# A change to a kernel

A Trainium2 kernel in raw Bass. Each change is traced through the code before it is run; then its result is given, and at the end why.

## The inputs

From the reference program:

~~~python
D_MODEL = 2048
BATCH = 1
SEQ = 256
DEPTH = 1
MIX_WIDTH = D_MODEL
RWKV_WIDTH = MIX_WIDTH // 2
RWKV_HEAD_DIM = 64
RWKV_HEADS = RWKV_WIDTH // RWKV_HEAD_DIM
DECAY_LORA = max(32, int(round(1.8 * RWKV_WIDTH ** 0.5 / 32)) * 32)
AAA_LORA = max(32, int(round(1.8 * RWKV_WIDTH ** 0.5 / 32)) * 32)
GATE_LORA = max(32, int(round(0.6 * RWKV_WIDTH ** 0.8 / 32)) * 32)
RWKV_COLS = 3 * RWKV_WIDTH + DECAY_LORA + AAA_LORA + GATE_LORA
DIFF_WIDTH = MIX_WIDTH - RWKV_WIDTH
DIFF_HEAD_DIM = 64
DIFF_V_DIM = 2 * DIFF_HEAD_DIM
DIFF_HEADS = DIFF_WIDTH // DIFF_V_DIM
DIFF_COLS = 3 * DIFF_WIDTH
IN_COLS = RWKV_COLS + DIFF_COLS
D_FF = 4 * D_MODEL
ROPE_THETA = 10000.0
Q_BLOCK = 128
LN_EPS = 1e-5
RWKV_GN_EPS = 64e-5
SUBLN_EPS = 1e-5
DEEPNORM_ALPHA = (2 * DEPTH) ** 0.25
DEEPNORM_BETA = (8 * DEPTH) ** -0.25
kernel_name = "hymba_rwkv7_diffattn_deepnorm"
~~~

The reference program's inputs, by name, type and shape:

~~~text
x: float32 [1, 256, 2048]
positions: int32 [1, 256]
w_in: float32 [1, 2048, 6432]
mu_shift: float32 [1, 3360]
rwkv_w0: float32 [1, 1024]
rwkv_w_up: float32 [1, 64, 1024]
rwkv_a0: float32 [1, 1024]
rwkv_a_up: float32 [1, 64, 1024]
rwkv_g_up: float32 [1, 160, 1024]
rwkv_k_k: float32 [1, 1024]
rwkv_k_a: float32 [1, 1024]
rwkv_r_k: float32 [1, 16, 64]
rwkv_gn_gain: float32 [1, 1024]
rwkv_gn_bias: float32 [1, 1024]
diff_lambda_q1: float32 [1, 64]
diff_lambda_k1: float32 [1, 64]
diff_lambda_q2: float32 [1, 64]
diff_lambda_k2: float32 [1, 64]
diff_subln_gain: float32 [1, 128]
w_out: float32 [1, 2048, 2048]
ln1_gain: float32 [1, 2048]
ln1_bias: float32 [1, 2048]
w_ff1: float32 [1, 2048, 8192]
w_ff2: float32 [1, 8192, 2048]
ln2_gain: float32 [1, 2048]
ln2_bias: float32 [1, 2048]
~~~

## The kernel

This version passes the check below. Parts that the changes do not touch are left out, as marked.

~~~python
import math
from contextlib import ExitStack
import numpy as np
import concourse.bass as bass
from concourse import mybir
ALU = mybir.AluOpType
ACT = mybir.ActivationFunctionType
F32 = mybir.dt.float32
F32R = mybir.dt.float32r
I32 = mybir.dt.int32
AX_X = mybir.AxisListType.X
P = 128
D = 2048
S = 256
TT_ = S // P
DFF = 4 * D
RW = D // 2
HD = 64
NB = RW // P
DH = 8
KT = D // P
C = 64
# ... lines 23 to 30 left out
UNITS = 32
# ... lines 32 to 44 left out
V_MU, V_KK, V_KA, V_RK, V_A0, V_GG, V_GB, V_SG, V_INVF, V_SIGN, V_GNEPS, V_SUBEPS, V_LNEPS = (
    0, 27, 35, 43, 51, 59, 67, 75, 76, 77, 78, 79, 80)
V_IN = 81
# ... lines 48 to 56 stand in the diff
def shape_constants():
    p, q = np.arange(P)[:, None], np.arange(P)[None, :]
    same = p // C == q // C
    out = np.zeros((P, C_ALL), np.float32)
    out[:, C_SU:C_SU + P] = same & (p < q)
# ... lines 62 to 73 stand in the diff
    out[:C, C_SUMW + 14] = 1.0
    out[C:, C_SUMW + 15] = 1.0
    out[:, C_SUMW + 30 + 7] = 1.0
    for b in range(NB):
        at = C_SEL + b * P
        out[2 * b, at:at + C] = 1.0
        out[2 * b + 1, at + C:at + P] = 1.0
        out[b, at + NB * P:at + NB * P + P] = 1.0
    return out
def build(nc, t):
    ctx = ExitStack()
    with ctx:
        BASE, SL_BYTES = 16512, 8192
        SMALL = BASE + 25 * SL_BYTES
        def at(name, slot, shape, dtype=F32, byte=0):
            return nc.alloc_sbuf_tensor_at(name, shape, dtype, offset=BASE + slot * SL_BYTES + byte)
# ... lines 90 to 101 left out
        kr = at("kr", 14, [P, NB, TT_, 2, P])
        e2 = at("e2", 16, [P, NB, S])
        bt = at("bt", 17, [P, NB, S])
        krv = at("krv", 18, [P, 3 * NB, S])
        ki = at("ki", 21, [P, NB, S])
        qk = at("qk", 22, [P, 2 * DH, S])
        xstage = at("xstage", 22, [P, KT, S])
        vd = at("vd", 24, [P, TT_, RW])
# ... lines 110 to 118 left out
        amask = at("amask", 0, [P, 3 * P])
        sm = at("sm", 0, [P, 2, 3 * P], byte=2048)
        pr = at("pr", 0, [P, 2, 3 * P], byte=5120)
        att = at("att", 1, [P, 3 * P])
        attT = at("attT", 1, [P, 3 * P], byte=1536)
        lamv = at("lamv", 1, [P, 4, HD], byte=3072)
# ... lines 125 to 138 stand in the diff
        z1 = at("z1", 22, [P, NB, TT_, P])
# ... lines 140 to 147 stand in the diff
        yf = at("yf", 20, [P, NB, S])
        gup = at("gup", 10, [P, 2, RW])
        gsq = at("gsq", 24, [P, NB, S])
        xres = at("xres", 22, [P, TT_, D])
# ... lines 152 to 156 left out
        cst = small("cst", 0, [P, C_SMALL])
# ... lines 158 to 164 left out
        mx = small("mx", 1944, [P, 2, 4])
        nmx = small("nmx", 1952, [P, 2, 4])
        sums = small("sums", 1960, [P, 2, 4])
        coef = small("coef", 1968, [P, 2, 4])
        lam = small("lam", 1976, [P, 4])
        stats = [small("stats0", 1984, [P, 4, 6]), small("stats1", 1944, [P, 4, 6])]
        moments = [small("moments0", 2008, [P, 4]), small("moments1", 1968, [P, 4])]
        ps = ctx.enter_context(nc.psum_tensor("ps", [P, 8, 512], F32))
# ... lines 173 to 190 left out
        s_rk, s_bon, s_kk, s_pl = sem("bonus_terms"), sem("bonus_sums"), sem("kk_ready"), sem("pool_step")
# ... lines 192 to 195 left out
        s_sc, s_smd, s_exp, s_at, s_atc, s_o, s_oc = (
            sem("scores_ready"), sem("masked_scores_ready"), sem("probs_ready"), sem("attention_transposed"),
            sem("attention_T_copied"), sem("head_out"), sem("head_out_copied"))
        s_attn, s_attd = sem("attention_ready"), sem("attention_step")
        s_osq, s_oss, s_ord, s_ydn = (
            sem("out_squares"), sem("out_sums"), sem("out_inverses"), sem("diff_out_ready"))
        s_init, s_px, s_xm, s_ptx, s_upd = (
# ... lines 203 to 205 left out
        s_kb, s_kbm, s_z1p, s_z1 = sem("kb_products"), sem("kb_masked"), sem("z1_products"), sem("z1_ready")
# ... lines 207 to 210 left out
        s_y, s_yc = sem("y_products"), sem("y_copied")
# ... lines 212 to 229 left out
        def over(ap, n):
            return ap.unsqueeze(1).broadcast_to([ap.shape[0], n, ap.shape[1]])
        def f(ap):
# ... lines 233 to 257 stand in the diff
            return slice(HD * hp, HD * hp + HD)
        def tok(a):
            return slice(P * a, P * a + P)
        @block.sync
        def _(sp):
            def slab(n, k, src):
                if not (isinstance(n, int) and n < NST):
                    sp.wait_ge(s_lo, n - (NST - 1))
                sp.dma_start(stage[k % NST][:, :], src).then_inc(s_stage[k % NST], 16)
# ... lines 267 to 277 left out
            sp.dma_start(vec[:, 0:V_IN], t["vecs"]).then_inc(s_vecl, 16)
            slab(2, 2, t["w_in"][2])
            sp.dma_start(wup[:, :], t["w_up"]).then_inc(s_lup, 16)
            sp.dma_start(aup[64:128, :], t["a_up"]).then_inc(s_lup, 16)
            sp.dma_start(cst[:, :], t["consts"][:, 0:C_SMALL]).then_inc(s_cst, 16)
            slab(3, 3, t["w_in"][3])
            sp.dma_start(posi[:, :], t["positions"].partition_broadcast(P)).then_inc(s_pos, 16)
            slabs(4, 0, (G_OUT - 4) // 4, t["w_in"][4:, :, :])
            for g in range(G_OUT // 4 * 4, G_OUT):
                slab(g, g, t["w_in"][g])
            sp.wait_ge(s_lo, G_OUT)
# ... lines 289 to 300 stand in the diff
            sp.wait_ge(s_sp, 2 * (NC - 1))
            sp.dma_start(gup[:, :, :], t["g_up"]).then_inc(s_gup, 16)
            sp.wait_ge(s_ydn, 4)
            for g in range(G_OUT, G_OUT + 4):
                slab(g, g, t["w_out"][g - G_OUT])
            sp.wait_ge(s_y, 4)
            sp.dma_start(xres[:, :, :], t["x"].rearrange("(a p) d -> p a d", p=P)).then_inc(s_xres, 16)
            sp.dma_start(gain1[:, :], t["ln1_gain"].partition_broadcast(P)).then_inc(s_ln1c, 16)
            sp.dma_start(bias1[:, :], t["ln1_bias"].partition_broadcast(P)).then_inc(s_ln1c, 16)
            slabs(G_OUT + 4, 0, KT // 4 - 1, t["w_out"][4:, :, :])
            slabs(G_FF1, 0, N_FF1 // 2, t["w_ff1"])
            sp.dma_start(gain2[:, :], t["ln2_gain"].partition_broadcast(P)).then_inc(s_ln2c, 16)
            sp.dma_start(bias2[:, :], t["ln2_bias"].partition_broadcast(P)).then_inc(s_ln2c, 16)
# ... lines 314 to 321 left out
        def _(pe):
            def mm(out, lhsT, rhs, start=True, stop=True):
                return pe.matmul(out, lhsT, rhs, start=start, stop=stop, skip_group_check=True)
# ... lines 325 to 369 left out
            for n in range(2 * NB):
                b, bk = n % NB, 4 + n % 4
# ... lines 372 to 382 left out
            with pe.Fori(0, NB // 4) as i:
                for jj in range(2):
                    for c in range(PER):
# ... lines 386 to 391 left out
                        if c == 2:
                            pe.wait_ge(s_rk, i * 2 + (jj + 1))
                            mm(ps[:, 6 + jj, :], BD, rkt_[:, :, :]).then_inc(s_bon, 1)
            for m in range(2):
                pe.wait_ge(s_free, 2 + N_MIX - 1 + m)
                for s in range(4):
# ... lines 398 to 400 left out
                    for j in range(4):
                        k = 4 * s + j
                        for a in range(TT_):
                            acc = ps[:, 2 * m + a, :]
                            cols = slice(512 * j, 512 * j + 512)
                            mm(acc, acthi[:, k, tok(a)], whi[w][:, cols], start=(k == 0), stop=False)
# ... lines 407 to 463 stand in the diff
                pe.wait_ge(s_sumw, 16)
                for h in range(DH):
                    last = mm(ps[0:DH, 6, 0:S], sumw[:, 37 - h:45 - h], osq[:, h, :], start=(h == 0), stop=(h == DH - 1))
                last.then_inc(s_oss, 1)
            def head_spread(p):
# ... lines 469 to 471 left out
                if p >= 2:
                    pe.wait_ge(s_ydn, p - 1)
# ... lines 474 to 478 left out
            pe.wait_ge(s_pl, 4 * NB // 2)
            level_x(0)
            for n in range(len(STEPS)):
# ... lines 482 to 488 stand in the diff
                src = [lambda b: krv[:, 2 * NB + b, :], lambda b: bt[:, b, :], lambda b: ki[:, b, :]][n // 4]
                if n >= 6:
                    pe.wait_ge(s_trc, n - 5)
                for b2 in range(2):
                    for a in range(TT_):
# ... lines 494 to 519 stand in the diff
                rw = slice(cb, cb + C)
                if c:
                    for G in range(2):
                        pe.wait_ge(s_st, 2 * (c - 1) + G + 1)
                        for j in range(4):
                            b = 4 * G + j
                            last = mm(ps[rw, 3 * G, P * j:P * j + P], kr[:, b, a, 0, rw], st[c][:, b, :])
                        last.then_inc(s_ks, 1)
                for G in range(2):
                    if c:
                        pe.wait_ge(s_zc, 2 * (c - 1) + G + 1)
                    if c:
                        pe.wait_ge(s_uc, 2 * (c - 1) + G + 1)
                    for j in range(4):
# ... lines 534 to 540 stand in the diff
                    break
                for G in range(2):
                    pe.wait_ge(s_uc, 2 * c + G + 1)
                    for j in range(4):
                        b = 4 * G + j
                        o = ps[:, 3 * G + 2, P * j:P * j + P]
                        mm(o, ktm[rw, b, a, :], vtm[rw, b, a, :], stop=False)
# ... lines 548 to 569 stand in the diff
                mm(ps[:, g, :], BD, yf[:, 2 * g:2 * g + 2, :]).then_inc(s_mean, 1)
            def square_sums(g):
                if g == 0:
# ... lines 573 to 583 left out
            def gate(g):
                for j in range(2):
                    b = 2 * g + j
                    for q in range(2):
                        last = mm(ps[:, 4 + g, S * j:S * j + S], gup[:, q, P * b:P * b + P], sg[q][:, :],
                                  start=(q == 0), stop=(q == 1))
                last.then_inc(s_gate, 1)
            pe.wait_ge(s_uc, 2 * NC)
            read_out(0)
            read_out(1)
            mean(0)
            read_out(2)
            mean(1)
            read_out(3)
            mean(2)
            square_sums(0)
            pe.wait_ge(s_gup, 16)
            gate(0)
            mean(3)
            square_sums(1)
# ... lines 604 to 655 left out
        def _(act):
            def A(out, in_, func, **kw):
                return act.activation(out, in_, func, **kw)
# ... lines 659 to 690 left out
            for n in range(2 * NB):
                b, bk = n % NB, 4 + n % 4
# ... lines 693 to 736 left out
            for m in range(2):
# ... lines 738 to 741 left out
                act.wait_ge(s_used, g + 4)
                act.wait_ge(s_rotd, N_QK)
                for a in range(TT_):
# ... lines 745 to 752 stand in the diff
                        last = A(pr[:, c, o:o + P * (a + 1)], sm[:, c, o:o + P * (a + 1)], ACT.Exp,
# ... lines 754 to 764 stand in the diff
            for n in range(12):
                act.wait_ge(s_tr, n + 1)
                dst = (vtm, btm, ktm)[n // 4]
                j = n % 4
# ... lines 769 to 777 stand in the diff
                    act.wait_ge(s_u, 2 * c + G + 1)
                    A(um[cb:cb + C, 4 * G:4 * G + 4, a, :],
# ... lines 780 to 786 stand in the diff
            copied(0)
            copied(1)
            squared(0)
# ... lines 790 to 798 left out
            act.wait_ge(s_ydn, 4)
            A(shi[0][:, :], yt[:, 0, :], ACT.Copy).then_inc(s_ahi, 1)
# ... lines 801 to 853 left out
        def _(dve):
            TTn, TS, STT = dve.tensor_tensor, dve.tensor_scalar, dve.scalar_tensor_tensor
# ... lines 856 to 912 left out
            with dve.Fori(0, NB // 4) as i:
                for jj in range(2):
                    def pair(x, o=0):
                        return x[:, bass.ds(i * 4 + (2 * jj + o), 2), :]
# ... lines 917 to 919 left out
                    for c in range(PER):
                        m, k0 = PER * jj + c, G_MIX + 2 * (PER * jj + c)
                        p0 = 2 * (m % 2)
                        if c == 1:
                            for fb in range(2):
                                b = i * 4 + (2 * jj + fb)
# ... lines 926 to 931 stand in the diff
                            dve.wait_ge(s_ew, E + 2)
                            dve.wait_ge(s_free, i * (2 * PER) + (PER * jj + 4))
                            for fb in range(2):
                                last = STT(rkt_[:, fb, :], one(krv, fb, NB), vcol(V_RK, i * 4 + (2 * jj + fb)),
                                           one(ki, fb), ALU.mult, ALU.mult)
# ... lines 937 to 940 left out
                        if c == 2:
                            dve.wait_ge(s_nrm, i * 2 + (jj + 1))
                            TS(inv[:, :, :], inv[:, :, :], 1e-12, None, ALU.max).then_inc(s_ew, 1)
                            dve.wait_ge(s_ew, E + 3)
                            dve.reciprocal(inv[:, 0, :], inv[:, 0, :]).then_inc(s_ew, 1)
# ... lines 946 to 964 left out
                        else:
# ... lines 966 to 968 left out
                            TTn(out, ps[:, p0:p0 + 2, 0:S], over(cosb[:, :], 2), ALU.mult).then_inc(s_free, 1)
                            TTn(rot[:, :, :], rot[:, :, :], over(sinb[:, :], 2), ALU.mult).then_inc(s_rotm, 1)
                            dve.wait_ge(s_rotm, i * 4 + (n + 1))
                            dve.wait_ge(s_free, i * (2 * PER) + (m + 3))
                            TTn(out, out, rot[:, :, :], ALU.add).then_inc(s_rotd, 1)
# ... lines 974 to 976 left out
            for j in range(2):
                dve.tensor_tensor_reduce(lamt[:, j, :], lamv[:, 2 * j, :], lamv[:, 2 * j + 1, :], 1.0, 0.0,
                                         ALU.mult, ALU.add, lam[:, j:j + 1]).then_inc(s_lamd, 1)
            dve.wait_ge(s_lame, 1)
            TTn(lam[:, 2:3], lam[:, 1:2], lam[:, 0:1], ALU.subtract).then_inc(s_lamd, 1)
            dve.wait_ge(s_lamd, 3)
# ... lines 983 to 1063 stand in the diff
                dve.wait_ge(s_spr, p + 1)
                y = yt[:, 2 * p:2 * p + 2, :]
                STT(y, y, col(V_G08), ps[:, 6 + p % 2, :].rearrange("p (h q) -> p h q", h=2), ALU.mult, ALU.mult
                    ).then_inc(s_ydn, 1)
            dve.wait_ge(s_gm, 3)
            dve.wait_ge(s_z1, 4)
            for c in range(NC):
                a, cb = c // 2, C * (c % 2)
                if c:
                    for G in range(2):
                        dve.wait_ge(s_ks, 2 * (c - 1) + G + 1)
# ... lines 1075 to 1132 left out
            def link(ins):
                nonlocal chain
                chain += 1
                ins.then_inc(s_lnk, 1)
                dve.wait_ge(s_lnk, chain)
# ... lines 1138 to 1203 left out
        def _(pool):
            PT = pool.tensor_tensor
            with pool.Fori(0, NB // 2) as j:
                def pair(x):
                    return x[:, bass.ds(j * 2, 2), :]
                kk, bb, kb_, e = pair(krv), pair(bt), pair(ki), pair(e2)
                kt = kr[:, bass.ds(j * 2, 2), :, 0, :]
                pool.wait_ge(s_kk, j + 1)
                PT(bb, bb, kk, ALU.mult).then_inc(s_pl, 1)
                PT(kt, kt, kk.rearrange("p b (a q) -> p b a q", a=TT_), ALU.mult).then_inc(s_pl, 1)
# ... lines 1214 to 1226 stand in the diff
                if c == 2:
                    pool.wait_ge(s_upd, updates(len(STEPS) - 1))
                PT(gm[c][:, :, :], over(BD, NB), gam[:, :, c:c + 1].broadcast_to([P, NB, P]), ALU.mult
                   ).then_inc(s_gm, 1)
            pool.wait_ge(s_hi, G_OUT + 1)
            PT(wlo[G_OUT % NHL][:, :], stage[G_OUT % NST][:, :], f(whi[G_OUT % NHL][:, :]), ALU.subtract
# ... lines 1233 to 1249 left out
def layout(inputs):
# ... lines 1251 to 1265 left out
    vecs = np.concatenate([
# ... lines 1267 to 1271 left out
        np.tile(inv_freq, 4).reshape(P, 1).astype(np.float32),
        np.tile(np.repeat(np.array([-1.0, 1.0], np.float32), 32), 2).reshape(P, 1),
        np.full((P, 1), GN_EPS, np.float32), np.full((P, 1), SUB_EPS, np.float32),
        np.full((P, 1), LN_EPS, np.float32)], axis=1)
# ... lines 1276 to 1301 left out
~~~

## The check

Each version is built for the chip and then run in the instruction-level simulator with its race detector on. The run must end, and the outputs must be finite and agree with the reference within bounds. A version can fail by a data race, a semaphore race, a deadlock, NaN or inf, wrong values, a read of memory that it has not written, or a refusal by the build. The simulator fills memory that was never written with NaN and refuses most reads of bytes that still belong to an earlier tile.

## Change 1, to the kernel above

~~~diff
--- before.py
+++ after.py
@@ -48,9 +48,11 @@
 V_OMMU, V_OMKA, V_G08 = 81, 108, 116
 V_ALL = 120
 C_SU, C_IU, C_ID, C_BD = 0, P, 2 * P, 3 * P
-C_SMALL = 4 * P
-C_LEV, C_M1T = C_SMALL, C_SMALL + 6 * P
-C_ATT = C_M1T + 128
+C_CSU, C_CIU, C_CID = 4 * P, 4 * P + C, 4 * P + 2 * C
+C_SMALL = 4 * P + 3 * C
+N_LEV = 7
+C_LEV = C_SMALL
+C_ATT = C_LEV + N_LEV * C
 C_SUMW = C_ATT + 384
 C_SEL = C_SUMW + 48
 C_ALL = C_SEL + 2 * NB * P
@@ -62,12 +64,17 @@
     out[:, C_IU:C_IU + P] = same & (p <= q)
     out[:, C_ID:C_ID + P] = p == q
     out[:, C_BD:C_BD + P] = same
+    r, e = p % C, np.arange(C)[None, :]
+    out[:, C_CSU:C_CSU + C] = r < e
+    out[:, C_CIU:C_CIU + C] = r <= e
+    out[:, C_CID:C_CID + C] = r == e
     for n in range(6):
         m = 1 << n
-        lev = (p // (2 * m) == q // (2 * m)) & (p // m % 2 == 1) & (q // m % 2 == 0)
-        out[:, C_LEV + n * P:C_LEV + (n + 1) * P] = lev
+        lower = (r // (2 * m) == e // (2 * m)) & (r // m % 2 == 1) & (e // m % 2 == 0)
+        upper = (r // (2 * m) == e // (2 * m)) & (r // m % 2 == 0) & (e // m % 2 == 1)
+        out[:, C_LEV + n * C:C_LEV + (n + 1) * C] = lower if n == 0 else lower | (r == e)
         if n == 0:
-            out[:, C_M1T:C_M1T + P] = lev.T
+            out[:, C_LEV + 6 * C:C_LEV + 7 * C] = upper
     causal = np.where(q > p, NEG, 0.0)
     out[:, C_ATT:C_ATT + P] = causal
     out[:, C_ATT + 2 * P:C_ATT + 3 * P] = causal
@@ -125,14 +132,14 @@
         lamt = at("lamt", 1, [P, 2, HD], byte=4096)
         osq = at("osq", 2, [P, DH, S])
         oinv = at("oinv", 1, [DH, S], byte=4608)
-        levc = at("levc", 3, [P, 7, P])
+        levc = at("levc", 3, [P, N_LEV, C])
         sumw = at("sumw", 3, [P, 48], byte=3584)
         sel8 = at("sel8", 3, [DH, DH, P], byte=4096)
-        AT = at("AT", 8, [P, 16, P])
-        TM = at("TM", 9, [P, 16, P])
-        XM = at("XM", 10, [P, 16, P])
-        TTh = [at("TTh0", 18, [P, 16, P]), at("TTh1", 16, [P, 16, P])]
-        kbt = [at(f"kbt{i}", 8, [P, 8, P], byte=4096 * i) for i in range(2)]
+        AT = at("AT", 18, [P, UNITS, C])
+        TM = at("TM", 13, [P, UNITS, C])
+        XM = at("XM", 10, [P, UNITS, C])
+        TT = at("TT", 16, [P, UNITS, C])
+        kbt = at("kbt", 8, [P, UNITS, C])
         vtm = at("vtm", 9, [P, NB, TT_, P])
         btm = at("btm", 10, [P, NB, TT_, P])
         ktm = at("ktm", 24, [P, NB, TT_, P])
@@ -140,8 +147,8 @@
         um = at("um", 23, [P, NB, TT_, P])
         st = [None, at("st1", 8, [P, NB, P]), at("st2", 8, [P, NB, P], byte=4096), at("st3", 11, [P, NB, P])]
         gm = [at("gm0", 20, [P, NB, P]), at("gm1", 20, [P, NB, P], byte=4096), at("gm2", 11, [P, NB, P], byte=4096)]
-        rbt = at("rbt", 4, [P, UNITS, P])
-        rkt = at("rkt", 6, [P, UNITS, P])
+        rbt = at("rbt", 4, [P, UNITS, C])
+        rkt = at("rkt", 6, [P, UNITS, C])
         sel16 = at("sel16", 21, [2 * NB, NB, P])
         ginv = at("ginv", 21, [2 * NB, S], byte=4096)
         sumg = at("sumg", 21, [P, 32], byte=5120)
@@ -233,25 +240,31 @@
             return ap.bitcast(F32)
         SU, IU, ID = cst[:, C_SU:C_SU + P], cst[:, C_IU:C_IU + P], cst[:, C_ID:C_ID + P]
         BD = cst[:, C_BD:C_BD + P]
+        CSU, CIU, CID = (cst[:, o:o + C] for o in (C_CSU, C_CIU, C_CID))
         M1, M1T = levc[:, 0, :], levc[:, 6, :]
+        def mask(ap):
+            return ap.bitcast(I32)
         def banks(a, n=2, lo=0, hi=512):
             return ps[:, a:a + n, lo:hi]
-        def units(g):
-            return [(hp * 4 + b2 * 2 + a, hp, 2 * g + b2, a) for hp in range(2) for b2 in range(2) for a in range(TT_)]
-        def quad(s):
-            return [(4 * s + j, P * j, s % 2, 2 * (s // 2) + j // 2, j % 2) for j in range(4)]
-        def TTm(u):
-            return TTh[u // 16][:, u % 16, :]
         def unit(b, hp, a):
             return (b // 2) * 8 + hp * 4 + (b % 2) * 2 + a
+        def chunk_rows(c):
+            return slice(C * c, C * c + C)
+        def chunk_cols(a, c):
+            return slice(P * a + C * c, P * a + C * c + C)
         READ = 6
-        STEPS = [(half, lev, s) for half in range(2) for lv in range(6)
+        STEPS = [(lev, s) for lv in range(6)
                  for lev, s in [(lv, q) for q in range(4)] + ([(READ, lv - 1)] if 1 <= lv <= 4 else [])]
-        PER_HEAD = len(STEPS) // DH
-        def setups(n):
-            return sum(lev == 0 for _, lev, _ in STEPS[:n + 1])
+        HEAD_STEPS = 3
+        SCORES, MASKED, PROBS, WEIGHTS, TURNED, MIXED = 1, 1, 2, 3, 5, 6
+        def head_at(n, part):
+            h, r = divmod(n - part, HEAD_STEPS)
+            return h if r == 0 and 0 <= h < DH else None
         def updates(n):
-            return sum(lev not in (0, READ) for _, lev, _ in STEPS[:n + 1])
+            return sum(lev not in (0, READ) for lev, _ in STEPS[:n + 1])
+        def level_before(n):
+            lev, s = STEPS[n]
+            return STEPS.index((lev - 1, s))
         def ln_done(eng, n, a, q):
             eng.wait_ge((s_lnp, s_lnd)[a], 4 * n + q + 1)
         def hr(hp):
@@ -289,12 +302,12 @@
             sp.dma_start(amask[:, :], t["consts"][:, C_ATT:C_ATT + 3 * P]).then_inc(s_attc, 16)
             for j in range(4):
                 sp.dma_start(lamv[:, j, :], t["lam"][j:j + 1, :].partition_broadcast(P)).then_inc(s_attc, 16)
-            sp.dma_start(levc[:, :, :], t["consts"][:, C_LEV:C_LEV + 7 * P].rearrange("p (l q) -> p l q", l=7)
+            sp.dma_start(levc[:, :, :], t["consts"][:, C_LEV:C_LEV + N_LEV * C].rearrange("p (l q) -> p l q", l=N_LEV)
                          ).then_inc(s_levc, 16)
             sp.dma_start(sel8[:, :, :], t["consts"][0:DH, C_SEL + NB * P:C_SEL + 2 * NB * P]
                          .rearrange("p (h q) -> p h q", q=P)).then_inc(s_sel8, 16)
             sp.dma_start(sumw[:, :], t["consts"][:, C_SUMW:C_SUMW + 48]).then_inc(s_sumw, 16)
-            sp.wait_ge(s_kb, 4)
+            sp.wait_ge(s_kb, 2)
             sp.dma_start(sel16[:, :, :], t["consts"][0:2 * NB, C_SEL:C_SEL + NB * P]
                          .rearrange("p (h q) -> p h q", q=P)).then_inc(s_sel16, 16)
             sp.dma_start(sumg[:, :], t["consts"][:, C_SUMW:C_SUMW + 32]).then_inc(s_sumg, 16)
@@ -407,57 +420,82 @@
                             mm(acc, actlo[:, k, tok(a)], whi[w][:, cols], start=False, stop=False)
                             last = mm(acc, acthi[:, k, tok(a)], wlo[w][:, cols], start=False, stop=(k == KT - 1))
                     last.then_inc(s_used, 1)
-            def attention(h, part):
-                if part == 0:
-                    if h:
-                        pe.wait_ge(s_osq, h)
+            def scores(h):
+                if h >= 2:
+                    pe.wait_ge(s_atc, h - 1)
+                    pe.wait_ge(s_osq, h - 1)
+                for a in range(TT_):
                     for c in range(2):
-                        for a in range(TT_):
-                            o = (0, P)[a]
-                            last = mm(ps[:, 6 + c, o:o + P * (a + 1)], qk[hr(c), h, tok(a)],
-                                      qk[hr(c), DH + h, 0:P * (a + 1)])
-                    last.then_inc(s_sc, 1)
-                elif part == 4:
-                    pe.wait_ge(s_attn, h + 1)
-                    for j in range(3):
-                        last = pe.transpose(ps[:, 6, P * j:P * j + P], att[:, P * j:P * j + P], ID)
-                    last.then_inc(s_at, 1)
-                elif part == 5:
-                    pe.wait_ge(s_atc, h + 1)
-                    mm(ps[:, 7, 0:S], vd[:, 0, P * h:P * h + P], attT[:, 0:S], stop=False)
-                    mm(ps[:, 7, P:S], vd[:, 1, P * h:P * h + P], attT[:, S:3 * P], start=False).then_inc(s_o, 1)
+                        o = (0, P)[a]
+                        last = mm(ps[:, 6 + c, o:o + P * (a + 1)], qk[hr(c), h, tok(a)],
+                                  qk[hr(c), DH + h, 0:P * (a + 1)])
+                last.then_inc(s_sc, 1)
+            def turn_weights(h):
+                pe.wait_ge(s_attn, h + 1)
+                pe.wait_ge(s_smd, min(h + 2, DH))
+                for j in range(3):
+                    last = pe.transpose(ps[:, 6, P * j:P * j + P], att[:, P * j:P * j + P], ID)
+                last.then_inc(s_at, 1)
+            def mix_values(h):
+                pe.wait_ge(s_atc, h + 1)
+                mm(ps[:, 7, 0:S], vd[:, 0, P * h:P * h + P], attT[:, 0:S], stop=False)
+                mm(ps[:, 7, P:S], vd[:, 1, P * h:P * h + P], attT[:, S:3 * P], start=False).then_inc(s_o, 1)
+            def pairs_by_head(n, left, right):
+                s, bk = STEPS[n][1], 2 * (n % 3)
+                for side, (lhs, rhs) in enumerate((left, right)):
+                    for j in range(4):
+                        b, a, o = 2 * s + j // 2, j % 2, 256 * side + C * j
+                        for c in range(2):
+                            for hp in range(2):
+                                last = mm(ps[chunk_rows(c), bk + hp, o:o + C], lhs(hp, b, a, c), rhs(hp, b, a, c))
+                return last
+            def tb(hp, b, a, c):
+                return bt[hr(hp), b, chunk_cols(a, c)]
+            def tki(hp, b, a, c):
+                return ki[hr(hp), b, chunk_cols(a, c)]
+            def tk(hp, b, a, c):
+                return kr[hr(hp), b, a, 0, chunk_rows(c)]
+            def tr(hp, b, a, c):
+                return kr[hr(hp), b, a, 1, chunk_rows(c)]
+            def halves_of(n, a0, b0):
+                bk = 2 * (n % 3)
+                for c0 in range(2):
+                    for j in range(4):
+                        for c, jj, bank in ((c0, j, bk), (1 - c0, 4 + j, bk + 1)):
+                            u, rows_ = 8 * STEPS[n][1] + jj, chunk_rows(c)
+                            last = mm(ps[rows_, bank, C * j:C * j + C], a0[rows_, u, :], b0[rows_, u, :])
+                return last
             def level_x(n):
-                half, lev, s = STEPS[n]
-                bk = 2 * (n % 3)
+                lev, s = STEPS[n]
                 if n >= 3:
-                    if STEPS[n - 3][1] not in (0, READ):
+                    if STEPS[n - 3][0] not in (0, READ):
                         pe.wait_ge(s_upd, updates(n - 3))
                     else:
                         pe.wait_ge(s_xm, n - 2)
                 if lev == 0:
-                    for u, o, hp, b, a in quad(4 * half + s):
-                        mm(ps[:, bk, o:o + P], kr[hr(hp), b, a, 0, :], bt[hr(hp), b, tok(a)])
-                        last = mm(ps[:, bk + 1, o:o + P], bt[hr(hp), b, tok(a)], kr[hr(hp), b, a, 0, :])
+                    last = pairs_by_head(n, (tk, tb), (tb, tk))
                 elif lev == READ:
-                    for u, o, hp, b, a in quad(4 * half + s):
-                        mm(ps[:, bk, o:o + P], bt[hr(hp), b, tok(a)], kr[hr(hp), b, a, 1, :])
-                        last = mm(ps[:, bk + 1, o:o + P], ki[hr(hp), b, tok(a)], kr[hr(hp), b, a, 1, :])
+                    last = pairs_by_head(n, (tb, tr), (tki, tr))
                 else:
                     if lev == 1:
-                        pe.wait_ge(s_init, 4 * half + s + 1)
-                    for u, o, hp, b, a in quad(4 * half + s):
-                        last = mm(ps[:, bk, o:o + P], AT[:, u % 16, :], TM[:, u % 16, :])
+                        pe.wait_ge(s_xm, level_before(n) + 1)
+                    else:
+                        pe.wait_ge(s_upd, updates(level_before(n)))
+                    last = halves_of(n, AT, TM)
                 last.then_inc(s_px, 1)
             def level_t(n):
-                half, lev, s = STEPS[n]
-                bk = 2 * (n % 3)
+                lev, s = STEPS[n]
                 if lev in (0, READ):
                     return
                 pe.wait_ge(s_xm, n + 1)
-                for u, o, hp, b, a in quad(4 * half + s):
-                    if lev < 5:
-                        mm(ps[:, bk, o:o + P], TTm(u), XM[:, u % 16, :])
-                    last = mm(ps[:, bk + 1, o:o + P], XM[:, u % 16, :], TTm(u))
+                if lev == 5:
+                    last = halves_of(n, XM, TT)
+                else:
+                    for c0 in range(2):
+                        for j in range(8):
+                            for c, bank, a0, b0 in ((c0, 0, TT, XM), (1 - c0, 1, XM, TT)):
+                                u, rows_ = 8 * s + j, chunk_rows(c)
+                                last = mm(ps[rows_, 2 * (n % 3) + bank, C * j:C * j + C], a0[rows_, u, :], b0[rows_, u, :])
                 last.then_inc(s_ptx, 1)
             def head_sums():
                 pe.wait_ge(s_osq, DH)
@@ -482,7 +520,10 @@
                 if n + 1 < len(STEPS):
                     level_x(n + 1)
                 level_t(n)
-                attention(n // PER_HEAD, n % PER_HEAD)
+                for part, work in ((SCORES, scores), (TURNED, turn_weights), (MIXED, mix_values)):
+                    h = head_at(n, part)
+                    if h is not None:
+                        work(h)
             head_sums()
             pe.wait_ge(s_upd, updates(len(STEPS) - 1))
             for n in range(12):
@@ -494,26 +535,30 @@
                         o = P * (2 * b2 + a)
                         last = pe.transpose(ps[:, n % 6, o:o + P], src(2 * (n % 4) + b2)[:, tok(a)], ID)
                 last.then_inc(s_tr, 1)
-            def kb(g):
-                if g >= 2:
-                    pe.wait_ge(s_kbm, g - 1)
-                for ul, hp, b, a in units(g):
-                    o = P * (ul % 4)
-                    last = mm(ps[:, 4 * (g % 2) + hp, o:o + P], ki[hr(hp), b, tok(a)], kr[hr(hp), b, a, 0, :])
+            def kb(G):
+                for b2 in range(4):
+                    for a in range(TT_):
+                        for c in range(2):
+                            for hp in range(2):
+                                o, b = C * (2 * b2 + a), 4 * G + b2
+                                last = mm(ps[chunk_rows(c), 4 * G + hp, o:o + C], tki(hp, b, a, c), tk(hp, b, a, c))
                 last.then_inc(s_kb, 1)
+            def value_terms(G):
+                pe.wait_ge(s_kbm, G + 1)
+                for c0 in range(2):
+                    for j in range(8):
+                        for c, bank in ((c0, 0), (1 - c0, 1)):
+                            b, a, hp = 4 * G + 2 * bank + j // 4, j // 2 % 2, j % 2
+                            rows_ = chunk_rows(c)
+                            last = mm(ps[rows_, 4 * G + 2 + bank, C * j:C * j + C], kbt[rows_, unit(b, hp, a), :],
+                                      vtm[rows_, b, a, hr(hp)])
+                last.then_inc(s_z1p, 1)
             pe.wait_ge(s_trc, 12)
             pe.wait_ge(s_oss_read, 1)
             kb(0)
-            for g in range(4):
-                if g + 1 < 4:
-                    kb(g + 1)
-                pe.wait_ge(s_kbm, g + 1)
-                if g >= 2:
-                    pe.wait_ge(s_z1, g - 1)
-                for ul, hp, b, a in units(g):
-                    o = P * (2 * (b % 2) + a) + HD * hp
-                    last = mm(ps[:, 4 * (g % 2) + 2, o:o + HD], kbt[g % 2][:, ul, :], vtm[:, b, a, hr(hp)])
-                last.then_inc(s_z1p, 1)
+            kb(1)
+            value_terms(0)
+            value_terms(1)
             pe.wait_ge(s_z1, 4)
             for c in range(NC):
                 a, cb = c // 2, C * (c % 2)
@@ -534,7 +579,7 @@
                         b = 4 * G + j
                         for hp in range(2):
                             last = mm(ps[rw, 3 * G + 1, P * j + HD * hp:P * j + HD * hp + HD],
-                                      TTm(unit(b, hp, a))[:, rw], z1[:, b, a, hr(hp)])
+                                      TT[rw, unit(b, hp, a), :], z1[rw, b, a, hr(hp)])
                     last.then_inc(s_u, 1)
                 head_spread(c)
                 if c == NC - 1:
@@ -548,22 +593,26 @@
                         last = mm(o, btm[rw, b, a, :], um[rw, b, a, :], start=False)
                     last.then_inc(s_sp, 1)
             def read_out(g):
-                if g >= 2:
-                    pe.wait_ge(s_ydn, g + 1)
-                for b2 in range(2):
-                    b = 2 * g + b2
-                    for a in range(TT_):
-                        o = P * (2 * b2 + a)
-                        for hp in range(2):
-                            out = ps[hr(hp), 4 + g, o:o + P]
-                            u = unit(b, hp, a)
-                            mm(out, vtm[:, b, a, hr(hp)], rkt[:, u, :], stop=False)
-                            last = mm(out, um[:, b, a, hr(hp)], rbt[:, u, :], start=False)
+                if g == 2:
+                    pe.wait_ge(s_ydn, 4)
+                spots = [(2 * g + b2, a, 256 * (g % 2) + C * (2 * b2 + a)) for b2 in range(2) for a in range(TT_)]
+                for b, a, o in spots:
+                    u0 = unit(b, 0, a)
+                    for hp in range(2):
                         for cc in range(2):
-                            c = 2 * a + cc
-                            if c:
-                                last = mm(ps[:, 4 + g, o + C * cc:o + C * cc + C], st[c][:, b, :],
-                                          kr[:, b, a, 1, C * cc:C * cc + C], start=False)
+                            rows_, out = chunk_rows(cc), ps[hr(hp), 4 + 2 * (g // 2) + cc, o:o + C]
+                            mm(out, vtm[rows_, b, a, hr(hp)], rkt[rows_, u0 + 4 * hp, :],
+                               start=(b == 2 * g and a == 0), stop=False)
+                    for hp in range(2):
+                        for cc in range(2):
+                            rows_, out = chunk_rows(cc), ps[hr(hp), 4 + 2 * (g // 2) + cc, o:o + C]
+                            last = mm(out, um[rows_, b, a, hr(hp)], rbt[rows_, u0 + 4 * hp, :], start=False)
+                for b, a, o in spots:
+                    for cc in range(2):
+                        c = 2 * a + cc
+                        if c:
+                            last = mm(ps[:, 4 + 2 * (g // 2) + cc, o:o + C], st[c][:, b, :],
+                                      kr[:, b, a, 1, C * cc:C * cc + C], start=False)
                 last.then_inc(s_y, 1)
             def mean(g):
                 pe.wait_ge(s_yc, g + 1)
@@ -745,8 +794,10 @@
                     A(vd[:, a, 512 * m:512 * m + 512], ps[:, 2 * m + a, :], ACT.Copy).then_inc(s_vdc, 1)
             act.wait_ge(s_lamd, 2)
             A(lam[:, 0:2], lam[:, 0:2], ACT.Exp).then_inc(s_lame, 1)
-            for h in range(DH):
+            def probs(h):
                 act.wait_ge(s_smd, h + 1)
+                if h:
+                    act.wait_ge(s_attn, h)
                 for c in range(2):
                     for a in range(TT_):
                         o = (0, P)[a]
@@ -754,11 +805,33 @@
                                  scale=HD ** -0.5, bias=nmx[:, 0, 2 * c + a:2 * c + a + 1],
                                  accum_out=sums[:, 0, 2 * c + a:2 * c + a + 1])
                 last.then_inc(s_exp, 1)
+            def weights_turned(h):
                 act.wait_ge(s_at, h + 1)
+                if h:
+                    act.wait_ge(s_o, h)
                 A(attT[:, :], ps[:, 6, 0:3 * P], ACT.Copy).then_inc(s_atc, 1)
+            def values_mixed(h):
                 act.wait_ge(s_o, h + 1)
                 A(yt[:, h, :], ps[:, 7, 0:S], ACT.Copy).then_inc(s_oc, 1)
                 A(osq[:, h, :], ps[:, 7, 0:S], ACT.Square).then_inc(s_osq, 1)
+            def level_t(n):
+                lev, s = STEPS[n]
+                if lev in (0, READ):
+                    return
+                bk, u = 2 * (n % 3), slice(8 * s, 8 * s + 8)
+                act.wait_ge(s_ptx, updates(n))
+                if lev < 5:
+                    A(TM[:, u, :].rearrange("p u q -> p (u q)"), ps[:, bk, :], ACT.Copy)
+                    A(TT[:, u, :].rearrange("p u q -> p (u q)"), ps[:, bk + 1, :], ACT.Copy).then_inc(s_upd, 1)
+                else:
+                    A(TT[:, u, :].rearrange("p (k u) q -> p k (u q)", k=2), banks(bk, 2, 0, 256), ACT.Copy
+                      ).then_inc(s_upd, 1)
+            for n in range(len(STEPS)):
+                level_t(n)
+                for part, work in ((PROBS, probs), (TURNED, weights_turned), (MIXED, values_mixed)):
+                    h = head_at(n, part)
+                    if h is not None:
+                        work(h)
             act.wait_ge(s_oss, 1)
             A(oinv[:, :], ps[0:DH, 6, 0:S], ACT.Sqrt, scale=1.0 / P, bias=vec[0:DH, V_SUBEPS:V_SUBEPS + 1]
               ).then_inc(s_oss_read, 1)
@@ -769,9 +842,10 @@
                 A(dst[:, 2 * j:2 * j + 2, :, :].rearrange("p b a q -> p (b a q)"), ps[:, n % 6, :], ACT.Copy
                   ).then_inc(s_trc, 1)
             for g in range(4):
-                act.wait_ge(s_z1p, g + 1)
-                A(z1[:, 2 * g:2 * g + 2, :, :].rearrange("p b a q -> p (b a q)"), ps[:, 4 * (g % 2) + 2, :], ACT.Copy
-                  ).then_inc(s_z1, 1)
+                if g % 2 == 0:
+                    act.wait_ge(s_z1p, g // 2 + 1)
+                A(z1[:, 2 * g:2 * g + 2, :, :].rearrange("p b a q -> p (b a q)"), ps[:, 4 * (g // 2) + 2 + g % 2, :],
+                  ACT.Copy).then_inc(s_z1, 1)
             for c in range(NC):
                 a, cb = c // 2, C * (c % 2)
                 for G in range(2):
@@ -780,7 +854,9 @@
                       ps[cb:cb + C, 3 * G + 1, :].rearrange("p (b q) -> p b q", b=4), ACT.Copy).then_inc(s_uc, 1)
             def copied(g):
                 act.wait_ge(s_y, g + 1)
-                A(yf[:, 2 * g:2 * g + 2, :].rearrange("p b q -> p (b q)"), ps[:, 4 + g, :], ACT.Copy).then_inc(s_yc, 1)
+                A(yf[:, 2 * g:2 * g + 2, :].rearrange("p b (a c q) -> p c (b a) q", a=TT_, c=2),
+                  banks(4 + 2 * (g // 2), 2, 256 * (g % 2), 256 * (g % 2) + 256).rearrange("p c (u q) -> p c u q", q=C),
+                  ACT.Copy).then_inc(s_yc, 1)
             def squared(g):
                 act.wait_ge(s_cen, g + 1)
                 A(gsq[:, 2 * g:2 * g + 2, :], yf[:, 2 * g:2 * g + 2, :], ACT.Square).then_inc(s_gsq, 1)
@@ -926,6 +1002,7 @@
                                 last = TS(one(ki, fb), one(bt, fb), vcol(V_KA, b), vcol(V_OMKA, b), ALU.mult, ALU.add)
                             last.then_inc(s_ew, 1)
                             dve.wait_ge(s_ew, E + 1)
+                            TS(pair(bt), pair(bt), -1.0, None, ALU.mult)
                             dve.wait_ge(s_free, i * (2 * PER) + (PER * jj + 3))
                             TTn(pair(ki), K, pair(ki), ALU.mult).then_inc(s_ew, 1)
                         if c == 2:
@@ -983,81 +1060,75 @@
             TS(lam[:, 3:4], lam[:, 2:3], LAMBDA_INIT, None, ALU.subtract).then_inc(s_lamd, 1)
             dve.wait_ge(s_lamd, 4)
             ad = 0
-            def attention(h, part):
+            def att_link(ins):
                 nonlocal ad
-                def link(ins):
-                    nonlocal ad
-                    ad += 1
-                    ins.then_inc(s_attd, 1)
-                    dve.wait_ge(s_attd, ad)
-                if part == 0:
-                    dve.wait_ge(s_sc, h + 1)
-                    for c in range(2):
-                        for a in range(TT_):
-                            o = (0, P)[a]
-                            last = dve.tensor_tensor_reduce(
-                                sm[:, c, o:o + P * (a + 1)], ps[:, 6 + c, o:o + P * (a + 1)],
-                                amask[:, o:o + P * (a + 1)], 1.0, -3e38, ALU.add, ALU.max,
-                                mx[:, 0, 2 * c + a:2 * c + a + 1])
-                    link(last)
-                    TS(nmx[:, 0, :], mx[:, 0, :], -HD ** -0.5, None, ALU.mult).then_inc(s_smd, 1)
-                elif part == 3:
-                    dve.wait_ge(s_exp, h + 1)
-                    link(dve.reciprocal(coef[:, 0, :], sums[:, 0, :]))
-                    TS(coef[:, 0, 2:4], coef[:, 0, 2:4], lam[:, 3:4], None, ALU.mult)
+                ad += 1
+                ins.then_inc(s_attd, 1)
+                dve.wait_ge(s_attd, ad)
+            def masked(h):
+                dve.wait_ge(s_sc, h + 1)
+                if h:
+                    dve.wait_ge(s_exp, h)
+                for c in range(2):
                     for a in range(TT_):
                         o = (0, P)[a]
-                        last = TS(att[:, o:o + P * (a + 1)], pr[:, 0, o:o + P * (a + 1)], coef[:, 0, a:a + 1], None,
-                                  ALU.mult)
-                    link(last)
-                    for a in range(TT_):
-                        o = (0, P)[a]
-                        last = STT(att[:, o:o + P * (a + 1)], pr[:, 1, o:o + P * (a + 1)],
-                                   coef[:, 0, 2 + a:3 + a], att[:, o:o + P * (a + 1)], ALU.mult, ALU.add)
-                    last.then_inc(s_attn, 1)
+                        last = dve.tensor_tensor_reduce(
+                            sm[:, c, o:o + P * (a + 1)], ps[:, 6 + c, o:o + P * (a + 1)],
+                            amask[:, o:o + P * (a + 1)], 1.0, -3e38, ALU.add, ALU.max,
+                            mx[:, 0, 2 * c + a:2 * c + a + 1])
+                att_link(last)
+                TS(nmx[:, 0, :], mx[:, 0, :], -HD ** -0.5, None, ALU.mult).then_inc(s_smd, 1)
+            def weighted(h):
+                dve.wait_ge(s_exp, h + 1)
+                if h:
+                    dve.wait_ge(s_at, h)
+                att_link(dve.reciprocal(coef[:, 0, :], sums[:, 0, :]))
+                TS(coef[:, 0, 2:4], coef[:, 0, 2:4], lam[:, 3:4], None, ALU.mult)
+                for a in range(TT_):
+                    o = (0, P)[a]
+                    last = TS(att[:, o:o + P * (a + 1)], pr[:, 0, o:o + P * (a + 1)], coef[:, 0, a:a + 1], None,
+                              ALU.mult)
+                att_link(last)
+                for a in range(TT_):
+                    o = (0, P)[a]
+                    last = STT(att[:, o:o + P * (a + 1)], pr[:, 1, o:o + P * (a + 1)],
+                               coef[:, 0, 2 + a:3 + a], att[:, o:o + P * (a + 1)], ALU.mult, ALU.add)
+                last.then_inc(s_attn, 1)
+            def over8(ap):
+                return ap.unsqueeze(1).unsqueeze(1).broadcast_to([P, 2, 4, C])
             def level_x(n):
-                half, lev, s = STEPS[n]
-                bk, u, uh = 2 * (n % 3), slice(4 * s, 4 * s + 4), TTh[half]
-                ab = ps[:, bk, :].rearrange("p (u q) -> p u q", q=P)
-                bb = ps[:, bk + 1, :].rearrange("p (u q) -> p u q", q=P)
+                lev, s = STEPS[n]
+                bk = 2 * (n % 3)
+                def by_head(x):
+                    return x[:, 8 * s:8 * s + 8, :].rearrange("p (h u) q -> p h u q", h=2)
+                ab, bb = (banks(bk, 2, o, o + 256).rearrange("p h (u q) -> p h u q", q=C) for o in (0, 256))
                 dve.wait_ge(s_px, n + 1)
                 if lev == 0:
-                    STT(TM[:, u, :], ab, -1.0, over(M1, 4), ALU.mult, ALU.mult)
-                    STT(uh[:, u, :], bb, -1.0, over(M1T, 4), ALU.mult, ALU.mult)
-                    TTn(AT[:, u, :], bb, over(SU, 4), ALU.mult).then_inc(s_xm, 1)
+                    dve.wait_ge(s_init, s + 1)
+                    dve.copy_predicated(by_head(AT), mask(over8(CSU)), bb)
+                    dve.copy_predicated(by_head(TM), mask(over8(M1)), ab)
+                    dve.copy_predicated(by_head(TT), mask(over8(M1T)), bb).then_inc(s_xm, 1)
                 elif lev == READ:
-                    ur = slice(16 * half + 4 * s, 16 * half + 4 * s + 4)
-                    TTn(rbt[:, ur, :], ab, over(IU, 4), ALU.mult)
-                    TTn(rkt[:, ur, :], bb, over(IU, 4), ALU.mult).then_inc(s_xm, 1)
+                    TTn(by_head(rbt), ab, over8(CIU), ALU.mult)
+                    TTn(by_head(rkt), bb, over8(CIU), ALU.mult).then_inc(s_xm, 1)
                 else:
-                    TTn(XM[:, u, :], ab, over(levc[:, lev, :], 4), ALU.mult).then_inc(s_xm, 1)
-            def level_t(n):
-                half, lev, s = STEPS[n]
-                if lev in (0, READ):
-                    return
-                bk, u = 2 * (n % 3), slice(4 * s, 4 * s + 4)
-                ab = ps[:, bk, :].rearrange("p (u q) -> p u q", q=P)
-                bb = ps[:, bk + 1, :].rearrange("p (u q) -> p u q", q=P)
-                tm, tt = TM[:, u, :], TTh[half][:, u, :]
-                dve.wait_ge(s_ptx, updates(n))
-                if lev < 5:
-                    TTn(tm, tm, ab, ALU.subtract)
-                    TTn(tt, tt, bb, ALU.subtract).then_inc(s_upd, 1)
-                else:
-                    TTn(tt, bb, tt, ALU.subtract).then_inc(s_upd, 1)
+                    TTn(by_head(XM), ab, over8(levc[:, lev, :]), ALU.mult).then_inc(s_xm, 1)
             dve.wait_ge(s_levc, 16)
             level_x(0)
             for n in range(len(STEPS)):
                 if n + 1 < len(STEPS):
                     level_x(n + 1)
-                level_t(n)
-                attention(n // PER_HEAD, n % PER_HEAD)
-            for g in range(4):
-                dve.wait_ge(s_kb, g + 1)
-                if g >= 2:
-                    dve.wait_ge(s_z1p, g - 1)
-                TTn(kbt[g % 2][:, :, :], banks(4 * (g % 2)).rearrange("p h (u q) -> p (h u) q", q=P), over(SU, 8),
-                    ALU.mult).then_inc(s_kbm, 1)
+                for part, work in ((MASKED, masked), (WEIGHTS, weighted)):
+                    h = head_at(n, part)
+                    if h is not None:
+                        work(h)
+            for G in range(2):
+                dve.wait_ge(s_kb, G + 1)
+                for hp in range(2):
+                    last = TTn(kbt[:, 16 * G:16 * G + 16, :].rearrange("p (b h u) q -> p h b u q", b=2, h=2)[:, hp],
+                               ps[:, 4 * G + hp, :].rearrange("p (b u q) -> p b u q", b=2, q=C),
+                               over8(CSU), ALU.mult)
+                last.then_inc(s_kbm, 1)
             dve.wait_ge(s_oss_read, 1)
             dve.reciprocal(oinv[:, :], oinv[:, :]).then_inc(s_ord, 1)
             def head_norm(p):
@@ -1214,13 +1285,13 @@
                 pool.wait_ge(s_pl, j * 4 + 2)
                 PT(bb, bb, e, ALU.mult).then_inc(s_pl, 1)
                 PT(kb_, kb_, e, ALU.mult).then_inc(s_pl, 1)
-            for q in range(8):
-                u = slice(4 * (q % 4), 4 * (q % 4) + 4)
-                n = STEPS.index((q // 4, 0, q % 4))
-                pool.wait_ge(s_xm, n + 1)
-                PT(TM[:, u, :], TM[:, u, :], over(ID, 4), ALU.add)
-                tt = TTh[q // 4][:, u, :]
-                PT(tt, tt, over(ID, 4), ALU.add).then_inc(s_init, 1)
+            pool.wait_ge(s_bon, NB // 2)
+            pool.wait_ge(s_pl, 2 * NB)
+            for s in range(4):
+                u = slice(8 * s, 8 * s + 8)
+                for x in (AT, TM, TT):
+                    last = pool.tensor_copy(x[:, u, :], over(CID, 8))
+                last.then_inc(s_init, 1)
             for c in range(3):
                 if c == 0:
                     pool.wait_ge(s_tr, 4)
~~~

### Trace

1. Hunks in order.
- Constants: new `C_CSU/C_CIU/C_CID`, `C_SMALL` 704, `levc` [P,7,64].
- `AT` to slot 18, `TM` 13, `TT` 16, `kbt` slot 8, `rbt/rkt` [P,32,64].
- `STEPS` has 28 entries; `head_at`, `level_before`.
- SP: `s_kb` wait 4 to 2.
- PE: `scores/turn_weights/mix_values` (banks 6, 7), new level code (banks 0-5), `kb`, `value_terms`, `read_out` (banks 4-7).
- ACT: split attention, new `level_t`, `z1` and `yf` copies.
- DVE: added `TS(pair(bt), pair(bt), -1.0...)`; `masked/weighted`; `copy_predicated`; `kbt`.
- Pool: init copies of `CID` into `AT, TM, TT`, four `s_init`.

2. Space. Does `cst` grow into its neighbours? It starts at small offset 0 and grows from 512 to 704 words; the small tensors of lines 158 to 164 are left out, so no sum can be formed. Each [P,32,64] fp32 tile is 8192 bytes, one slot. `levc` ends at byte 1792, below `sumw` at 3584.

3. The added negation. Its neighbours on DVE, for c == 1:
- before: two `TS(one(ki, fb), one(bt, fb), ...)` read `bt`; `last.then_inc(s_ew, 1)`, then `dve.wait_ge(s_ew, E + 1)`. The overwrite of `bt` waits for its readers, closing the write-after-read.
- the new `TS` carries no `then_inc` and no wait follows on it. The next instruction `TTn(pair(ki), K, pair(ki))` does not touch `bt` and increments `s_ew`; `dve.wait_ge(s_ew, E + 2)` follows at c == 2.
- Pool reads `bb` after `pool.wait_ge(s_kk, j + 1)`. The `s_kk` increment is left out. The Trainium skill, "DVE: scalar operands, raw-bit mode, write accounting and state across instructions", calls the DVE queue one in-order queue; the printed `inv` steps that lead to `kk` come later at c == 2, behind `s_ew` waits on later instructions. No printed line lets Pool read early.

4. Schedule. `STEPS`: lev0 n=0-3; lev1 4-7, READ 8; lev2 9-12, READ 13; lev3 14-17, READ 18; lev4 19-22, READ 23; lev5 24-27. Updates total 20. `head_at`: scores and masked at n=3h+1, probs 3h+2, weighted 3h+3, turned 3h+5, mixed 3h+6. For h=7: 22, 23, 24, 26, 27, all inside 0-27.

5. Banks 6 and 7 on PE. Order: n=1 scores(0); n=4 scores(1); n=5 turn(0); n=6 mix(0); n=7 scores(2).
- scores(1) has no wait. Could it overwrite the scores of head 0 before `masked(0)` reads them? DVE runs `level_x(2)`, `masked(0)` (n=1), `level_x(3)`, and so on. PE at n=4 runs `level_t(4)` first, `pe.wait_ge(s_xm, 5)`, raised by DVE `level_x(4)`, issued after `masked(0)`, whose reduces were awaited through `att_link(last)`. That wait closes it.
- scores(h≥2): `s_atc ≥ h-1`, `s_osq ≥ h-1` cover head h-2's copies; head h-1's masked read is covered by turn(h-2) waiting `s_smd ≥ min(h, 8)`.
- turn(h) writes bank 6 after `s_smd ≥ h+2`; mix(h) writes bank 7 later on PE behind the same wait. The previous ACT read of bank 6 (atc h) was awaited by mix(h-1); the read of bank 7 (`s_osq ≥ h`) by scores(h+1). For h=7, scores(8) does not exist: mix(7) waits `s_atc ≥ 8`, raised by ACT `weights_turned(7)` at n=26, issued after `values_mixed(6)` at n=24. The order rests on ACT's FIFO queue, which the PSUM page states.
- ACT reading bank 6 while DVE reads it: masked(h+1) precedes turn(h), and masked(h+2) follows atc h+1. No overlap.

6. SBUF attention buffers: `sm/nmx` by `s_exp ≥ h`, `pr/sums` by `s_attn ≥ h`, `att` by `s_at ≥ h`, `attT` by `s_o ≥ h`. Each reuse has its wait.

7. Cycle? DVE `weighted(h)` (n=3h+3) needs `s_at ≥ h`, from PE n=3h+2, which needs `s_attn ≥ h` (DVE n=3h) and `s_smd ≥ h+1` (DVE n=3h+1), both earlier. PE scores(h) at 3h+1 needs `s_osq ≥ h-1` from ACT n=3h, which needs PE `level_t(3h)` and mix at 3h, earlier. PE `level_x(n+1)` waits `s_upd` for n-2 or `level_before` (at most n-3). All waits point backwards.

8. Level banks. `level_x(n)` reuses bank pair 2*(n%3) after `s_upd ≥ updates(n-3)` or `s_xm ≥ n-2`. `level_t(n)` overwrites after `s_xm ≥ n+1`; ACT reads after `s_ptx`. ACT rewrites `TM/TT` units only after the PE reads behind `s_ptx`. DVE rewrites `XM` after `s_px ≥ n+1`, whose PE work waited for the earlier update. Ordered.

9. Row tiles. The Trainium skill, "PSUM — Partial Sum Buffer", forbids different row tiles in one bank at once and reports the error for one bank × quadrant.
- `pairs_by_head`, `kb`: row tile hp writes bank bk+hp only.
- `halves_of`, `level_t`, `value_terms`: row tile c writes partitions `chunk_rows(c)`, so the two row tiles in a bank touch disjoint quadrants, and within one c0 pass they use different banks.
- `read_out`: row tile cc writes bank 4+2*(g//2)+cc only.
Within each of these functions no shared bank × quadrant between row tiles appears.

10. `read_out` accumulation. `start` holds for the first spot, once per (hp, cc), clearing that bank's bits on hp's quadrants; later spots use fresh columns and overwrite, then accumulate. For g=1 the clear removes bits only; g=0 is complete. The sums are right.

11. `read_out` against `copied`. g=0 writes banks 4, 5 columns 0-255 and raises `s_y` to 1. ACT `copied(0)` does `act.wait_ge(s_y, 1)` and reads `banks(4, 2, 0, 256)`. PE's next call is `read_out(1)`, with no wait (only g == 2 waits), writing banks 4, 5 columns 256-511 on all 128 partitions. `s_yc` is first awaited in `mean(0)`, after `read_out(1)`. Are the two kept apart? In the old code g used bank 4+g, so they were disjoint. Now ACT reads and PE writes the same banks and quadrants with nothing between them; the PSUM page says disjoint columns of one bank × quadrant still collide. The call order at lines 787 to 789 prints `copied(0)` directly, with no wait on `s_y ≥ 2`. The same holds for `copied(2)` and `read_out(3)` on banks 6, 7: `mean(1)` awaits only `s_yc ≥ 2`. This is an unordered bank conflict.

12. Remaining places.
- Pool init into `AT` (slot 18, `krv[:,0:8]`): `s_pl ≥ 16` covers Pool's readers. `TT` over `e2` is covered by `s_pl`; slot 13's earlier tenant is left out.
- `sel16` over `ki`: `s_kb` now totals 2, matching the wait.
- `kb(1)` banks 4, 5 follow `s_trc ≥ 12`; `value_terms(1)` banks 6, 7 follow `s_oss_read`, and `s_osq ≥ 8`.
- `copy_predicated`: one PSUM input, an int32 mask in SBUF, four dims; the Trainium skill does not say more on its mask pattern.
- Algebra: with `bt` negated, X's diagonal comes from `AT`'s identity times `TM`, so T·X gives T + T·L·T. Consistent.

13. Weighing. No printed line forces a build refusal; `copy_predicated` and the `cst` growth stay open. The unsignalled negation is closed only by DVE queue order and the waits on later DVE increments, and would also be a data race. The conflict of step 11 is unordered on every schedule and needs no unseen line. The forecast is a data race: ACT's `copied(0)` reading banks 4, 5 while `read_out(1)` writes them.

Verdict before the run: it fails with a data race (chance of passing: 14 in 100).

### Result

The version failed with a data race.

~~~text
PsumBankConflict: PSUM bank conflict (core 0): Activation READ(ps) and the earlier PE WRITE(ps) both use PSUM bank 4, partitions 0-31, and nothing orders them: the earlier instruction is PE instruction #3891 and engine Activation is only synchronized with PE instructions through #3882.
Prior Instruction I-3663 :  PE Matmult out=[dt.float32@ps_set+2368:[[4096, 64], [1, 64]]] in=[dt.float32@rkt_110_set+576:[[2048, 64], [1, 64]], dt.float32@vtm_98_set+640:[[2048, 64], [1, 64]]] start_tensor_calc=False stop_tensor_calc=False tile_size=(64, 64) tile_position=(0, 0) 
Current Instruction I-5707 : ACT Activation wait:S[y_products]>=1 out=[dt.float32@yf_114_set:[[2048, 128], [64, 2], [128, 4], [1, 64]]] in=[dt.float32@ps_set+2048:[[4096, 128], [512, 2], [1, 256]], 0, 1, 0] func=ActivationFunctionType.Copy  update:S[y_copied]++1
~~~

## Trying a fix

Step 11 found it: Activation I-5707, `copied(0)`, reads bank 4 after PE #3882, the end of `read_out(0)`; PE #3891 (I-3663) is the ninth matmul of `read_out(1)`. Making each `copied` await both halves of its bank pair also mends `copied(2)` on banks 6, 7.

~~~diff
--- before.py
+++ after.py
@@ -854,5 +854,5 @@
                       ps[cb:cb + C, 3 * G + 1, :].rearrange("p (b q) -> p b q", b=4), ACT.Copy).then_inc(s_uc, 1)
             def copied(g):
-                act.wait_ge(s_y, g + 1)
+                act.wait_ge(s_y, 2 * (g // 2) + 2)
                 A(yf[:, 2 * g:2 * g + 2, :].rearrange("p b (a c q) -> p c (b a) q", a=TT_, c=2),
                   banks(4 + 2 * (g // 2), 2, 256 * (g % 2), 256 * (g % 2) + 256).rearrange("p c (u q) -> p c u q", q=C),
~~~

The waits become 2, 2, 4, 4, so no copy reads a bank pair before its second `read_out` has ended. No cycle arises: `read_out(1)` needs no copy, and `read_out(3)` follows `mean(1)`, which needs only `s_yc` at 2. The remaining risk is `square_sums` in left-out lines: `copied(3)` now reads bank 6 as well as bank 7. A pass is likelier than not. Chance of passing: 83 in 100.

The patched version passed the check.

The run confirms the forecast: with `copied` waiting for 2, 2, 4, 4 the version passes, though the patched version was not run on a chip. The patch cures the fault, since each copy now follows both writers of its bank pair. It gives up the overlap of `copied(0)` with `read_out(1)`, which was the reported conflict, and of `copied(2)` with `read_out(3)`; the change's layout stays whole. The call of `copied(2)` stands in left-out lines, so it is inferred that its overlap was a conflict too.

## Why change 1 failed

The rule comes from the Trainium skill, "PSUM — Partial Sum Buffer": two engines on one bank × quadrant collide even on disjoint columns. When the two overlap in time on a chip, the run ends with `PSUM_COLLISION` and the reader mostly gets wrong data.

In the kernel before the change the wait for `g + 1` sufficed because each g owned bank `4 + g`.

The trace in hindsight. The forecast of the trace was right, and step 11 decided it.

Step 9 leaves two things out. "Within one c0 pass they use different banks" does not alone close the risk: across the two passes both row tiles write the same bank with no wait, as at the boundary in `halves_of`, and only the disjoint quadrants remain. And its line on `read_out` omits the closing matmuls with `st[c][:, b, :]`, which take all 128 rows and write the same banks and quadrants as the 64-row tiles, in PE queue order alone. The simulator's pass does not settle either on the chip.

Steps 2, 3 and 12, and step 11 on `copied(2)`, rested on left-out lines. The build accepted the `cst` growth and `copy_predicated`. Step 13 is false where it says that the unsignalled negation "would also be a data race": the patched version leaves it unchanged and raised no race in the check.

To carry over. When a change packs two output groups into different columns of one PSUM bank, recheck the reader: every matmul that writes that bank × quadrant must be ordered before the read or after it, not only those of the reader's own group.
